# A change to a kernel

A Trainium2 kernel in raw Bass. Each change is traced through the code before it is run; then its result is given, and at the end why.

## The inputs

From the reference program:

~~~python
D_MODEL = 1024
BATCH = 1
SEQ = 512
DEPTH = 1
N_Q_HEADS = 8
N_KV_HEADS = 2
HEAD_DIM = 64
ATTN_WIDTH = N_Q_HEADS * HEAD_DIM
WINDOW = 128
BLOCK = 128
CONV_WIDTH = D_MODEL - ATTN_WIDTH
CONV_K = 3
QKV_COLS = (N_Q_HEADS + 2 * N_KV_HEADS) * HEAD_DIM
IN_COLS = QKV_COLS + 3 * CONV_WIDTH
N_EXPERTS = 32
TOP_K = 4
D_FF = D_MODEL
SWIGLU_ALPHA = 1.702
SWIGLU_LIMIT = 7.0
MOE_BLOCK = 128
EPS = 1e-5
kernel_name = "hymba_conv_swa_sink_alibi_moe"
_drawn_inputs = setup_inputs
def setup_inputs(seed: int = 0) -> dict:
    key = jax.random.key(seed)
    ks = jax.random.split(key, 16)
    f32 = jnp.float32
    nrm = lambda k, shape, scale: jax.random.normal(k, shape, f32) * scale
    return {
        'x': nrm(ks[0], (BATCH, SEQ, D_MODEL), 1.0),
        'g_mix': 1.0 + nrm(ks[1], (DEPTH, D_MODEL), 0.02),
        'w_in': nrm(ks[2], (DEPTH, D_MODEL, IN_COLS), D_MODEL ** -0.5),
        'conv_w': nrm(ks[3], (DEPTH, CONV_K, CONV_WIDTH), CONV_K ** -0.5),
        'sinks': nrm(ks[4], (DEPTH, N_Q_HEADS), 0.5),
        'g_attn_out': 1.0 + nrm(ks[5], (DEPTH, ATTN_WIDTH), 0.02),
        'g_conv_out': 1.0 + nrm(ks[6], (DEPTH, CONV_WIDTH), 0.02),
        'w_out': nrm(ks[7], (DEPTH, D_MODEL, D_MODEL), D_MODEL ** -0.5),
        'g_ffn': 1.0 + nrm(ks[8], (DEPTH, D_MODEL), 0.02),
        'w_router': nrm(ks[9], (DEPTH, D_MODEL, N_EXPERTS), D_MODEL ** -0.5),
        'b_router': nrm(ks[10], (DEPTH, N_EXPERTS), 0.01),
        'w1': nrm(ks[11], (DEPTH, N_EXPERTS, D_MODEL, 2 * D_FF), D_MODEL ** -0.5),
        'b1': nrm(ks[12], (DEPTH, N_EXPERTS, 2 * D_FF), 0.02),
        'w2': nrm(ks[13], (DEPTH, N_EXPERTS, D_FF, D_MODEL), D_FF ** -0.5),
        'b2': nrm(ks[14], (DEPTH, N_EXPERTS, D_MODEL), 0.02),
        'g_final': 1.0 + nrm(ks[15], (D_MODEL,), 0.02),
    }
def setup_inputs(seed=0):
    import zlib
    import numpy as np
    out = dict(_drawn_inputs(seed))
    spreads = {}
    factors = {'b1': 6.77, 'b2': 7.859, 'g_final': 2.865}
    for name, (base, spread) in spreads.items():
        noise = np.random.default_rng([zlib.crc32(name.encode()), seed]).standard_normal(out[name].shape)
        drawn = base * np.exp(spread * noise) if base else spread * noise
        out[name] = __import__('jax').numpy.asarray(drawn.astype(out[name].dtype))
    for name, factor in factors.items():
        out[name] = (out[name] * factor).astype(out[name].dtype)
    return out
~~~

## The kernel

This version passes the check below. Parts that the changes do not touch are left out, as marked.

~~~python
from contextlib import ExitStack
import concourse.bass as bass
from concourse import mybir
F32 = mybir.dt.float32
F32R = mybir.dt.float32r
BF16 = mybir.dt.bfloat16
I32 = mybir.dt.int32
U32 = mybir.dt.uint32
ALU = mybir.AluOpType
ACT = mybir.ActivationFunctionType
AX_X = mybir.AxisListType.X
P = 128
D = 1024
SEQ = 512
TB = SEQ // P
KT = D // P
# ... lines 17 to 24 left out
QKV_TILES = QKV // P
E = 32
TOPK = 4
FF = 1024
SLOT = 2 * FF
W2_SLOTS = 4
W2_K = KT // W2_SLOTS
PER = KT + W2_SLOTS
RING = 16
# ... lines 34 to 48 left out
QUARTER = P // 4
MANY = HALF + QUARTER
# ... lines 51 to 53 left out
OVF_W = 4
TURNS = (0, 2, 1, 3)
W_OUT_LATE = (3, 4, 5)
W_OUT_EARLY = tuple(c for c in range(KT) if c not in W_OUT_LATE)
W_OUT_ORDER = (0, 1, 2, 3, 6, 7, 4, 5)
W_OUT_PLACES = (6, 7, 4, 5, 0, 1, 2, 3)
def head_place(h):
    return (h % 2) * (HEADS // 2) + h // 2
def place_head(at):
    return (at % (HEADS // 2)) * 2 + at // (HEADS // 2)
def layer_kernel(nc, x, g_mix, w_in, conv_w, sinks, g_attn_out, g_conv_out, w_out,
                 g_ffn, w_router, b_router, w1, b1, w2, b2, g_final, out):
    ctx = ExitStack()
    with ctx:
        def sb(name, shape, dt=F32):
            return ctx.enter_context(nc.sbuf_tensor(name, shape, dt))
        def sb_r(name, shape, offset, dt=F32R):
            return nc.alloc_sbuf_tensor_at(name, shape, dt, offset=offset)
        def sem(name):
            return ctx.enter_context(nc.semaphore(name))
        h2_dram = nc.dram_tensor("h2_rows", (SEQ, D), F32).ap()
        list_dram = nc.dram_tensor("slot_list", (LIST_RANKS * E, 2), I32).ap()
        y_dram = nc.dram_tensor("expert_rows", (ROWS, D), F32).ap()
        ovf_dram = nc.dram_tensor("overflow_table", (OVF_ROWS, OVF_W), I32).ap()
        X = sb("X", [P, TB, D])
# ... lines 79 to 85 left out
        ring2 = sb("ring2", [P, W2_SLOTS * SLOT])
        ring2_r = sb_r("ring2_r", [P, W2_SLOTS * SLOT], nc.sbuf_base - W2_SLOTS * SLOT * 4)
# ... lines 88 to 96 left out
        iota_r = sb_r("iota_r", [P, P], nc.sbuf_base - KT * P * 4, F32)
        ones_row = sb_r("ones_row", [1, P], nc.sbuf_base - P * 4, F32)
        pick = sb_r("pick", [P, 2, TB, P], nc.sbuf_base - KT * P * 4 + P * 4, BF16)
# ... lines 100 to 103 left out
        bias_split = sb("bias_split", [3 * E, 2 * FF + D], BF16)
# ... lines 105 to 107 left out
        earlier = sb("earlier", [P, P], BF16)
        ones_bf = sb("ones_bf", [P, P], BF16)
# ... lines 110 to 126 left out
        logit = sb("logit", [P, 2, E])
# ... lines 128 to 130 left out
        top_x = sb("top_x", [P, TB, TOPK])
        rt_small = sb("rt_small", [P, TB, 4])
# ... lines 133 to 139 stand in the diff
        row_f = sb("row_f", [P, TB, TOPK])
        first_row = sb("first_row", [P, TB])
# ... lines 142 to 161 left out
        ps = ctx.enter_context(nc.psum_tensor("ps", [P, 8, 512], F32))
# ... lines 163 to 165 left out
        def weight_tile(m):
# ... lines 167 to 169 left out
            else:
                n, part = (m - QKV_TILES) // 3, (m - QKV_TILES) % 3
                c0 = (1, 2, 0)[part] * CW + n * P
                raw, low, at = w_conv_sb, w_lo_conv, ((n % 2) * 3 + part) * KT * P
# ... lines 174 to 176 left out
        bias_raw = ring1[0:3 * E, spare + HEADS * 2 * P:spare + HEADS * 2 * P + 2 * FF]
# ... lines 178 to 197 left out
        bias_parts = ((bias_raw, 0), (upper[0:3 * E, :], 2 * FF))
# ... lines 199 to 202 left out
        glu_c, lin_c, sig, act_v = (xnT[:, 2 * n:2 * n + 2, :].rearrange("p k t -> p (k t)") for n in range(4))
        def ring(r, n=1):
            return ring_a[:, r:r + n, :] if r < PER else ring_b[:, r - PER:r - PER + n, :]
        y_rows = ring1[:, :].rearrange("p (k t n) -> p k t n", t=TB, k=TOPK)
        X_SUM, X_STD, X_R, A_STD, C_STD, H_SUM, H_STD, H_R, F_SUM, F_STD, F_R = range(0, 11 * TB, TB)
        def width(view, big):
            return view[:, 0:HALF * KT + (QUARTER * KT if big else 0)]
        B_GLU, B_BOTH, B_LIN, B_Y, B_T = 0, 1, 2, 4, 6
        ps_glu = ps[:, B_GLU:B_BOTH + 1, :].rearrange("p b n -> p (b n)")
# ... lines 212 to 216 left out
        slot_in = [sem(f"slot_in{r}") for r in range(RING)]
        dve_step, act_step, pool_step = sem("dve_step"), sem("act_step"), sem("pool_step")
# ... lines 219 to 232 left out
        wout_hi, wout_lo, mix_hi, mix_lo = sem("wout_hi"), sem("wout_lo"), sem("mix_hi"), sem("mix_lo")
        oproj_done, x2_half, std2_ready, h2_ready = sem("oproj_done"), sem("x2_half"), sem("std2_ready"), sem("h2_ready")
# ... lines 235 to 241 stand in the diff
        slots_ready, sel_ready = sem("slots_ready"), sem("sel_ready")
        cur_copied, cur_ready = sem("cur_copied"), sem("cur_ready")
# ... lines 244 to 247 left out
        prod_ready, actv_ready, act_turned = sem("prod_ready"), sem("actv_ready"), sem("act_turned")
# ... lines 249 to 257 left out
        def w1_slot(i, k):
            return i * PER - W2_SLOTS + k if i else k
        def w2_slot(i, k):
            return (i + 1) * PER + W2_SLOTS + k if i < E - 1 else E * PER - W2_SLOTS + k
        arrived = {}
# ... lines 263 to 276 stand in the diff
            return 16 * sum(2 if BIG[i] and i >= STATIC else 1 for i in range(upto + 1))
        def scatters(parity, upto):
# ... lines 279 to 294 left out
        def _(sp):
# ... lines 296 to 329 left out
            for part, c in enumerate(W_OUT_LATE):
                sp.wait_ge(part_done, 3 * (CT - 1) + part + 1)
                load_w_out(c, wout_last if part else wout_late)
            for t in range(TB):
                sp.dma_start(X[:, t, :], x[0, t * P:(t + 1) * P, :]).then_inc(x_in[t], 16)
            def load_w1(e, k, r):
# ... lines 336 to 343 stand in the diff
                if i == 2:
                    sp.wait_ge(order_ready, 1)
                ids.append(sp.value_load(order_row[0:1, i:i + 1], min_val=0, max_val=E - 1))
                for k in range(0, KT, 2):
# ... lines 348 to 356 stand in the diff
                for n in slots:
                    e, k = divmod(n, KT)
# ... lines 359 to 364 left out
            load_first(6, 8)
            sp.wait_ge(oproj_done, 2 * TB)
# ... lines 367 to 380 stand in the diff
                for t in range(TB):
                    sp.dma_start(y_rows[:, k, t, :], y_dram_v[k][:, t, :]).then_inc(yrow_in[k][t], 16)
# ... lines 383 to 389 left out
            def load_overflow(o, i):
                e = sp.value_load(ovf_row[0:1, bass.ds(o * OVF_W, 1)], min_val=0, max_val=E - 1)
# ... lines 392 to 398 stand in the diff
                for k in range(TOPK - 1):
                    load_row(k)
# ... lines 401 to 408 left out
        def _(pe):
            mm = pe.matmul
            def turn_rows(src, bank):
                for k in range(KT):
                    ins = pe.transpose(ps[:, bank + k // 4, (k % 4) * P:(k % 4 + 1) * P],
                                       src[:, k * P:(k + 1) * P], ident[:, :])
# ... lines 415 to 419 left out
            def project(m, bank, done):
                pe.wait_ge(tile_hi, m + 1)
                _, low, high = weight_tile(m)
                for k in range(KT):
                    mm(ps[:, bank, :], high[:, k, :], xnT_hi[:, k, :], start=(k == 0), stop=False)
                if m == 0:
                    pe.wait_ge(xn_lo, 2 * TB)
                for k in range(KT):
                    mm(ps[:, bank, :], high[:, k, :], xnT_lo[:, :, k, :], start=False, stop=False)
                pe.wait_ge(tile_lo, m + 1)
                for k in range(KT):
                    ins = mm(ps[:, bank, :], low[:, k, :], xnT_hi[:, k, :], start=False, stop=(k == KT - 1))
# ... lines 432 to 441 left out
            def scores_of(n, g):
# ... lines 443 to 451 left out
                for j in range(2):
                    for odd in range(2):
                        h, half = GRP * g + 2 * j + odd, odd * HD
                        ins = mm(ps[:, 2 * g + odd, j * 2 * P + k0 * P:(j + 1) * 2 * P],
# ... lines 456 to 468 left out
            def attend(n):
# ... lines 470 to 476 left out
                for g in range(KV_HEADS):
                    for kb in range(k0, 2):
                        for odd in range(2):
                            at = odd * (HEADS // 2) + 2 * g
                            ins = mm(ps[odd * HD:(odd + 1) * HD, 6 + n % 2, 2 * g * P:2 * (g + 1) * P],
# ... lines 482 to 508 left out
            def out_parts(t, n, k):
                half, c = k // CT, k % CT
                rows, chunk = slice(t * P, (t + 1) * P), n * CT + k // 2
                return (ps[:, 2 * (t % 2) + half, :], mixT_hi[:, k, rows], (attnT_lo, convT_lo)[half][:, c, rows],
                        w_out_hi[:, W_OUT_PLACES[chunk], k % 2, :], w_out_lo[:, chunk, k % 2, :])
            def high_high(t):
                pe.wait_ge(mix_hi, t + 1)
                for k in range(KT):
# ... lines 517 to 519 left out
                    mm(bank, high, w_high, start=(k % CT == 0), stop=False)
            def low_high(t):
                pe.wait_ge(mix_lo, t + 1)
                for k in range(KT):
                    bank, _, low, w_high, _ = out_parts(t, 0, k)
                    mm(bank, low, w_high, start=False, stop=False)
            def high_low(t):
                for k in range(KT):
# ... lines 528 to 530 left out
                    ins = mm(bank, high, w_low, start=False, stop=(k % CT == CT - 1))
# ... lines 532 to 542 left out
            def out_proj(t, n, amid=None):
                if n == 0:
                    pe.wait_ge(mix_lo, t + 1)
                elif t == 0:
                    pe.wait_ge(wout_lo, KT)
                pe.wait_ge(x2_half, n * TB + t - 1)
                for k in range(KT):
# ... lines 550 to 552 left out
                    mm(bank, high, w_high, start=(k % CT == 0), stop=False)
                    mm(bank, high, w_low, start=False, stop=False)
                    ins = mm(bank, low, w_high, start=False, stop=(k % CT == CT - 1))
                ins.then_inc(oproj_done, 1)
            def group_sums():
                pe.wait_ge(osqs_ready, TB)
                pe.wait_ge(csqs_ready, 1)
                for half, src in enumerate((attn_sqs, conv_sq[:, 0, :])):
                    for t in range(TB):
                        ins = mm(ps[:, 4, half * TB + t:half * TB + t + 1], src[:, t * P:(t + 1) * P], ones_col[:, :],
                                 start=True, stop=True)
                ins.then_inc(sums_done, 1)
            def turn_h2(t):
                pe.wait_ge(h2_ready, 2 * (t + 1))
                if t == 0:
                    pe.wait_ge(gstd_ready, 1)
                else:
                    pe.wait_ge(h2T_a, t)
                    pe.wait_ge(h2T_b, t)
                turn_rows(normed[:, t % 2, :], 4).then_inc(h2_turned, 1)
            def router(t):
                pe.wait_ge(h2T_a, t + 1)
                pe.wait_ge(h2T_b, t + 1)
                if t == 0:
                    pe.wait_ge(small_in, 16 * 8)
                    pe.wait_ge(consts_ready, 3)
                elif t >= 2:
                    pe.wait_ge(chosen_ready, t - 1)
                logits = ps[:, 6, t % 2 * E:(t % 2 + 1) * E]
                mm(logits, ones_row[:, :], b_rt[:, :], start=True, stop=False)
                for k in range(KT):
                    ins = mm(logits, xnT[:, k, t * P:(t + 1) * P], w_rt[:, k, :],
                             start=False, stop=(k == KT - 1))
                ins.then_inc(logits_done, 1)
            def rank(t):
# ... lines 588 to 598 stand in the diff
            out_proj(2, 0)
            out_proj(3, 0)
            out_proj(0, 1)
            out_proj(1, 1)
            turn_h2(0)
# ... lines 604 to 616 stand in the diff
                for t in range(TB):
                    for part in range(2):
                        ins = mm(ps[:, 5, e:e + 1], pick[:, e, t, :], tok_value[:, t, part:part + 1],
                                 start=(t == 0 and part == 0), stop=(t == TB - 1 and part == 1))
            ins.then_inc(tok_summed, 1)
            mm(ps[0:E, 4, 0:1], chosen_cum[:, TB, :], ones_bf[:, 0:1], start=True, stop=True)
            mm(ps[0:E, 4, E:2 * E], ones_bf[:, 0:E], chosen_cum[:, TB, :], start=True, stop=True).then_inc(counts_done, 1)
            pe.wait_ge(sort_ready, 1)
            mm(ps[0:1, 5, 2 * E:3 * E], expert_no[:, :], in_place[:, :], start=True, stop=True)
            mm(ps[0:3 * E, 5, 3 * E:4 * E], ident_bf[:, :, :].rearrange("e s f -> e (s f)"), in_place[:, :], start=True, stop=True)
            mm(ps[:, 5, 4 * E:6 * E], ones_bf[0:E, :], diag[:, :, :].rearrange("e s f -> e (s f)"), start=True, stop=True).then_inc(order_done, 1)
            pe.wait_ge(nb_ready, 1)
            mm(ps[0:OVF_ROWS, 4, 6 * E:7 * E], ovf_nb16[:, :], upto[:, :], start=True, stop=True)
            mm(ps[0:OVF_ROWS, 4, 7 * E:8 * E], ovf_nb16[:, :], ident_bf[:, 0, :], start=True, stop=True).then_inc(prefix_done, 1)
# ... lines 631 to 635 left out
            def turn(src, big, done):
                for c in range(6 if big else 4):
                    ins = pe.transpose(ps[:, B_T + c // 4, c % 4 * P:(c % 4 + 1) * P], src[:, c * P:(c + 1) * P], ident[:, :])
# ... lines 639 to 641 left out
            def x_of_parts(k):
                return blockT[:, k % 4, k // 4 * HALF:(k // 4 + 1) * HALF], blockT[:, 4 + k % 2, k // 2 * QUARTER:(k // 2 + 1) * QUARTER]
            def turn_block(i):
# ... lines 645 to 647 left out
                elif i:
# ... lines 649 to 653 left out
            def turn_act_of(i):
                pe.wait_ge(actv_ready, i + 1)
                if i == E - 1:
                    pe.wait_ge(actT_ready, 2 * i)
# ... lines 658 to 663 stand in the diff
                        mm(ps[half * HALF:(half + 1) * HALF, b, :], bias_sel[:, parity, half * HALF:(half + 1) * HALF],
# ... lines 665 to 671 stand in the diff
                        r, done, value = slot(k)
                        pe.wait_ge(done, value)
                        for b, at in ((B_GLU, 0), (B_LIN, FF)):
                            for half in range(2):
                                ins = mm(ps[half * HALF:(half + 1) * HALF, b, :], x_of(k)[0], ring(r)[:, 0, at + half * 512:at + (half + 1) * 512],
                                         start=False, stop=(k == KT - 1))
# ... lines 678 to 686 stand in the diff
                    mm(ps[half * HALF:(half + 1) * HALF, bank, :], bias_sel[:, parity, half * HALF:(half + 1) * HALF],
                       bias_split[:, 2 * FF + half * 512:2 * FF + (half + 1) * 512], start=True, stop=False).then_inc(w2_begun, 1 if big else 3)
                for q in range(4 if big else 0):
                    mm(ps[q * QUARTER:(q + 1) * QUARTER, bank + 1, 0:256], bias_sel[:, parity, q * QUARTER:(q + 1) * QUARTER],
                       bias_split[:, 2 * FF + q * 256:2 * FF + (q + 1) * 256], start=True, stop=False,
                       tile_position=(0, q * QUARTER)).then_inc(w2_begun, 1)
                steps = [(s, j) for s in range(W2_SLOTS) for j in range(W2_K)]
                for at in range(0, len(steps), GROUP):
                    for s, j in steps[at:at + GROUP]:
                        r, done, value = slot(s)
                        if j == 0:
                            pe.wait_ge(done, value)
                        for half in range(2):
                            ins = mm(ps[half * HALF:(half + 1) * HALF, bank, :], actT[:, s % 2 * W2_K + j, s // 2 * HALF:(s // 2 + 1) * HALF],
                                     ring(r)[:, 0, j * D + half * 512:j * D + (half + 1) * 512], start=False, stop=((s, j) == steps[-1]))
                            if j == W2_K - 1 and not big:
                                ins.then_inc(slot_used, 3)
                    for s, j in steps[at:at + GROUP if big else at]:
                        for q in range(4):
                            ins = mm(ps[q * QUARTER:(q + 1) * QUARTER, bank + 1, 0:256], actT[:, 4 + j, s * QUARTER:(s + 1) * QUARTER],
                                     ring(slot(s)[0])[:, 0, j * D + q * 256:j * D + (q + 1) * 256], start=False, stop=((s, j) == steps[-1]),
                                     tile_position=(0, q * QUARTER))
                            if j == W2_K - 1:
# ... lines 710 to 718 left out
            def second_product(i, parity, bank):
                pe.wait_ge(actT_ready, 2 * (i + 1))
                w2_product(BIG[i], parity, lambda k: (w2_slot(i, k) % RING, *arrived[w2_slot(i, k)]), bank)
# ... lines 722 to 739 left out
            def overflow(o, i):
# ... lines 741 to 746 left out
                def slot(c):
                    return c, slot_in[spare_slot(c)], (o + 1) * 16 + landed[spare_slot(c)]
                w1_product(True, 0, slot, x_of_parts)
                pe.wait_ge(actv_ready, i + 1)
                turn(act_v, True, act_turned)
                pe.wait_ge(actT_ready, i * 2 + 2)
                w2_product(True, 0, lambda k: slot(KT + k), B_Y)
            overflow_blocks(pe, overflow_count(pe), overflow)
        @block.vector
        def _(dve):
            v = nc.vector
            chain = [0]
            def then(ins):
                chain[0] += 1
                ins.then_inc(dve_step, 1)
                dve.wait_ge(dve_step, chain[0])
            def norm(src, dst, gain, std_col, r_col, done):
                then(v.reciprocal(stat[:, r_col:r_col + 1], stat[:, std_col:std_col + 1]))
                return v.scalar_tensor_tensor(out=dst, in0=src, scalar=stat[:, r_col:r_col + 1], in1=gain,
# ... lines 766 to 770 left out
            def low_xn(t):
                for b in range(2):
                    dve.wait_ge(xn_hi, 2 * t + b + 1)
                    half = slice(4 * b, 4 * b + 4)
# ... lines 775 to 777 left out
            then(v.memset(chosen_cum[:, 0, :], 0.0))
# ... lines 779 to 787 left out
            def bias_rest(part):
                raw, at = bias_parts[part]
                cols = slice(at, at + raw.shape[1])
                dve.wait_ge(bias_hi, part + 1)
                v.tensor_tensor(bias_split[E:2 * E, cols], raw[E:2 * E, :], bias_split[E:2 * E, cols], ALU.subtract)
                v.tensor_tensor(raw[2 * E:3 * E, :], raw[2 * E:3 * E, :], bias_split[2 * E:3 * E, cols], ALU.subtract).then_inc(bias_res, 1)
            def bias_low(part):
                raw, at = bias_parts[part]
                cols = slice(at, at + raw.shape[1])
                dve.wait_ge(bias_mid, part + 1)
                v.tensor_tensor(bias_split[2 * E:3 * E, cols], raw[2 * E:3 * E, :], bias_split[2 * E:3 * E, cols], ALU.subtract).then_inc(biases_ready, 1)
# ... lines 799 to 822 left out
            def biased_scores(n, g):
# ... lines 824 to 831 left out
                else:
                    for odd in range(2):
                        at = slice(odd * GRP + 2 * g, odd * GRP + 2 * g + 2)
# ... lines 835 to 842 left out
            def low_mix(t):
                dve.wait_ge(mix_hi, t + 1)
                rows = slice(t * P, (t + 1) * P)
# ... lines 846 to 849 left out
            for n in range(TB):
# ... lines 851 to 862 left out
                if n < TB - 1:
                    for part in range(3):
                        low_tile(QKV_TILES + 3 * (n + 1) + part)
# ... lines 866 to 908 left out
            def residual(t, n):
# ... lines 910 to 914 left out
                v.scalar_tensor_tensor(out=xt, in0=ps[:, 2 * (t % 2) + 1, :], scalar=r_group[:, 1, t:t + 1],
                                       in1=xt, op0=ALU.mult, op1=ALU.add).then_inc(x2_half, 1)
            def second_norm(t):
                dve.wait_ge(std2_ready, t + 1)
                if t >= 2:
                    dve.wait_ge(h2_turned, t - 1)
                    dve.wait_ge(h2_stored, 16 * t)
                then(v.reciprocal(stat[:, H_R + t:H_R + t + 1], stat[:, H_STD + t:H_STD + t + 1]))
                by_pair = normed[:, t % 2, :].rearrange("p (s j q) -> p j s q", j=2, q=P)
                for j in range(2):
                    src, gain = (at.rearrange("p (s q j) -> p j s q", j=2, q=P)[:, j, :, :] for at in (X[:, t, :], gain_ffn[:, :]))
                    v.scalar_tensor_tensor(out=by_pair[:, j, :, :], in0=src, scalar=stat[:, H_R + t:H_R + t + 1], in1=gain,
                                           op0=ALU.mult, op1=ALU.mult).then_inc(h2_ready, 1)
            def turned_h2(t):
                dve.wait_ge(h2_turned, t + 1)
                v.tensor_copy(xnT[:, 4:8, t * P:(t + 1) * P],
                              ps[:, 5, :].rearrange("p (k t) -> p k t", k=4)).then_inc(h2T_b, 1)
            def select(t):
                b = t % 2
                dve.wait_ge(logits_done, t + 1)
                then(v.tensor_copy(logit[:, b, :], ps[:, 6, b * E:(b + 1) * E]))
                then(v.max(top8[:, t, :], logit[:, b, :]))
                v.tensor_scalar(rt_small[:, t, 0:1], top8[:, t, 0:1], -1.0, None, ALU.mult).then_inc(negtop_ready, 1)
                then(v.max_index(top8_i[:, b, :], top8[:, t, :], logit[:, b, :]))
                then(v.tensor_copy(top_e[:, t, :], top8_i[:, b, 0:TOPK]))
                then(v.tensor_tensor(onehot[:, t, :, :], iota_e[:, :].unsqueeze(1).to_broadcast([P, TOPK, E]),
                                     top_e[:, t, :].unsqueeze(2).to_broadcast([P, TOPK, E]), ALU.is_equal))
                with nc.allow_low_precision(reason="sums of zeros and ones, at most 4"):
                    then(v.tensor_reduce(chosen[:, t, :], onehot[:, t, :, :].rearrange("p k e -> p e k"), AX_X, ALU.add))
                    v.tensor_tensor(chosen_cum[:, t + 1, :], chosen_cum[:, t, :], chosen[:, t, :], ALU.add).then_inc(chosen_ready, 1)
            def gates(t):
# ... lines 946 to 960 stand in the diff
            low_w_out(4)
            low_w_out(5)
# ... lines 963 to 967 left out
            second_norm(0)
            residual(1, 1)
# ... lines 970 to 995 stand in the diff
            then(v.scalar_tensor_tensor(out=ovf_m[:, 0, :], in0=ps[0:E, 4, E:2 * E], scalar=float(E), in1=key_bonus[:, :], op0=ALU.mult, op1=ALU.add))
            then(v.scalar_tensor_tensor(out=col[KEY], in0=ps[0:E, 4, 0:1], scalar=float(E), in1=own_bonus[:, :], op0=ALU.mult, op1=ALU.add))
            then(v.tensor_scalar(ovf_m[:, 1, :], ovf_m[:, 0, :], col[KEY], None, ALU.is_gt))
            then(v.tensor_reduce(col[RANK], ovf_m[:, 1, :], AX_X, ALU.add))
            then(v.tensor_scalar(in_place[:, :], place_rank[:, :], col[RANK], None, ALU.is_equal))
# ... lines 1001 to 1007 left out
            then(v.scalar_tensor_tensor(out=col[COUNT], in0=col[SMALL], scalar=float(QUARTER), in1=col[COUNT], op0=ALU.mult, op1=ALU.add))
            then(v.tensor_scalar(col[BLOCKS], col[COUNT], float(MANY), None, ALU.is_gt))
            for n in range(2, -(-(SEQ + QUARTER) // MANY)):
# ... lines 1011 to 1021 left out
            def list_entries():
                by_place = where[:, 0:E].unsqueeze(1)
                eighths, quarters, moved, moved_q = (picked.rearrange("p t k e -> p (t k e)")[:, n * TB * E:(n + 1) * TB * E].rearrange("p (t e) -> p t e", t=TB) for n in range(4))
                then(v.tensor_copy(moved.bitcast(I32), ranks[:, :, :]))
# ... lines 1026 to 1029 left out
                v.scalar_tensor_tensor(out=eighths, in0=moved, scalar=-9.0, in1=ranks[:, :, :], op0=ALU.mult, op1=ALU.add)
                then(v.tensor_scalar(quarters, ranks[:, :, :], 7.0, float(HALF - 16), ALU.mult, ALU.add))
                v.scalar_tensor_tensor(out=moved, in0=ranks[:, :, :], scalar=float(HALF), in1=eighths, op0=ALU.is_lt, op1=ALU.mult)
                then(v.scalar_tensor_tensor(out=moved_q, in0=moved_q, scalar=-31.0, in1=quarters, op0=ALU.mult, op1=ALU.add))
                then(v.scalar_tensor_tensor(out=eighths, in0=ranks[:, :, :], scalar=float(HALF), in1=moved_q, op0=ALU.is_ge, op1=ALU.mult))
                then(v.scalar_tensor_tensor(out=quarters, in0=ranks[:, :, :], scalar=float(MANY), in1=eighths, op0=ALU.is_lt, op1=ALU.mult))
                then(v.scalar_tensor_tensor(out=moved, in0=moved, scalar=7.0, in1=ranks[:, :, :], op0=ALU.mult, op1=ALU.add))
                then(v.tensor_tensor(ranks[:, :, :], moved, quarters, ALU.add))
                then(v.scalar_tensor_tensor(out=ranks[:, :, :], in0=ranks[:, :, :], scalar=float(E), in1=by_place.to_broadcast([P, TB, E]),
                                            op0=ALU.mult, op1=ALU.add))
                then(v.tensor_tensor(picked[:, :, :, :], onehot[:, :, :, :], ranks[:, :, :].unsqueeze(2).to_broadcast([P, TB, TOPK, E]), ALU.mult))
# ... lines 1041 to 1048 left out
                v.tensor_tensor(entry[:, :, :, 0:1].rearrange("p t k w -> p t (k w)"), row_f[:, :, :], first_row[:, :].unsqueeze(2).to_broadcast([P, TB, TOPK]),
                                ALU.add).then_inc(entries_ready, 1)
            def overflow_table():
# ... lines 1052 to 1058 left out
                then(v.tensor_scalar(m[:, 0, :], iota_e[0:OVF_ROWS, :], f[:, 0:1], None, ALU.is_equal))
# ... lines 1060 to 1064 left out
                then(v.scalar_tensor_tensor(out=f[:, 1:2], in0=f[:, 5:6], scalar=-float(QUARTER), in1=f[:, 1:2], op0=ALU.mult, op1=ALU.add))
# ... lines 1066 to 1068 left out
            def clamped(i, big, used):
                dve.wait_ge(slot_used, used)
                v.tensor_scalar(width(glu_c, big), width(ps_glu, big), LIMIT, None, ALU.min).then_inc(glu_ready, 1)
                if not (isinstance(i, int) and i == 0):
                    dve.wait_ge(actv_ready, i)
                if big:
                    v.tensor_scalar(lin_c[:, 512:768], ps[:, B_BOTH, 256:512], LIMIT, -LIMIT, ALU.min, ALU.max)
                v.tensor_scalar(lin_c[:, 0:512], ps[:, B_LIN, :], LIMIT, -LIMIT, ALU.min, ALU.max).then_inc(lin_ready, 1)
            def product(i, big):
                dve.wait_ge(glu_ready, i + 1)
                dve.wait_ge(lin_ready, i + 1)
                v.scalar_tensor_tensor(out=width(lin_c, big), in0=width(lin_c, big), scalar=1.0, in1=width(glu_c, big),
                                       op0=ALU.add, op1=ALU.mult).then_inc(prod_ready, 1)
            def activated(i, big):
                dve.wait_ge(prod_ready, i + 1)
# ... lines 1084 to 1092 stand in the diff
            def elementwise(i, _parity):
                clamped(i, BIG[i], USES * (w1_slot(i, KT - 1) + 1))
# ... lines 1095 to 1135 left out
        def _(act):
            a = nc.scalar
            chain = [0]
            def then(ins):
                chain[0] += 1
                ins.then_inc(act_step, 1)
                act.wait_ge(act_step, chain[0])
            def row_std(src, junk, n, total, col, done):
                then(a.activation(junk, src, ACT.Square, accum_out=stat[:, total:total + 1]))
# ... lines 1145 to 1147 left out
            def high_tile(m):
                if m == 0:
                    act.wait_ge(qkv_in, 16 * KT // 2)
                elif 2 <= m < QKV_TILES:
                    act.wait_ge(proj_done, m - 1)
                elif m == QKV_TILES:
                    act.wait_ge(conv_in, 16 * KT)
                    act.wait_ge(proj_done, QKV_TILES)
                elif m >= QKV_TILES + 6:
# ... lines 1157 to 1174 left out
            def bias_high(part):
                raw, at = bias_parts[part]
                act.wait_ge((bias1_in, bias2_in)[part], 48)
                a.activation(bias_split[:, at:at + raw.shape[1]], raw, ACT.Copy).then_inc(bias_hi, 1)
            def bias_middle(part):
                raw, at = bias_parts[part]
                act.wait_ge(bias_res, part + 1)
                a.activation(bias_split[2 * E:3 * E, at:at + raw.shape[1]], raw[2 * E:3 * E, :], ACT.Copy).then_inc(bias_mid, 1)
# ... lines 1183 to 1199 left out
            for part in range(3):
                high_tile(QKV_TILES + part)
# ... lines 1202 to 1208 left out
            def high_w_out(order):
# ... lines 1210 to 1212 left out
                elif order == 2:
                    act.wait_ge(scores_read, 2 * TB)
                elif order == 3:
                    act.wait_ge(wout_late, 16)
                elif order == 4:
                    act.wait_ge(part_done, 3 * CT)
                elif order == 6:
# ... lines 1220 to 1222 left out
            def high_mix(t):
                act.wait_ge(o_ready, t + 1)
                act.wait_ge(convT_ready, CT)
                rows = slice(t * P, (t + 1) * P)
                a.activation(mixT_hi[:, 0:CT, rows], attnT[:, :, rows], ACT.Copy)
                a.activation(mixT_hi[:, CT:KT, rows], convT[:, :, rows], ACT.Copy).then_inc(mix_hi, 1)
            for n in range(TB):
                k0 = 0 if n else 1
                if n < TB - 1:
                    for part in range(3):
                        high_tile(QKV_TILES + 3 * (n + 1) + part)
# ... lines 1234 to 1268 left out
            def turned_h2(t):
                act.wait_ge(h2_turned, t + 1)
                a.activation(xnT[:, 0:4, t * P:(t + 1) * P], ps[:, 4, :].rearrange("p (k t) -> p k t", k=4),
                             ACT.Copy).then_inc(h2T_a, 1)
            def gate_exp(t):
                act.wait_ge(negtop_ready, t + 1)
                a.activation(top_x[:, t, :], top8[:, t, 0:TOPK], ACT.Exp, bias=rt_small[:, t, 0:1],
                             accum_out=rt_small[:, t, 1:2]).then_inc(gexp_ready, 1)
            def squares_h2(t):
                act.wait_ge(x2_half, TB + t + 1)
# ... lines 1279 to 1284 left out
            store_h2(0)
            squares_h2(1)
# ... lines 1287 to 1302 stand in the diff
                    a.activation(out[:, 4:6, :], ps[:, B_T + 1, 0:2 * P].rearrange("p (c t) -> p c t", c=2), ACT.Copy).then_inc(done, 1)
            def turned_rows(i, big):
# ... lines 1305 to 1308 left out
                else:
                    turned(blockT, big, rows_ready)
            def turned_act(i, big):
                act.wait_ge(act_turned, i + 1)
                turned(actT, big, actT_ready)
            def sigmoid(i, big):
                act.wait_ge(glu_ready, i + 1)
                if not (isinstance(i, int) and i == 0):
                    act.wait_ge(actv_ready, i)
                a.activation(width(sig, big), width(glu_c, big), ACT.Sigmoid, scale=ALPHA).then_inc(sig_ready, 1)
            def gated(big, parity, bank, gates):
                if big:
                    a.activation(gated_y[:, parity, 512:768], ps[:, bank + 1, 0:256], ACT.Copy, scale=gates[:, QUARTERS, 1:2].bitcast(F32))
                a.activation(gated_y[:, parity, 0:512], ps[:, bank, :], ACT.Copy, scale=gates[:, HALVES, 1:2].bitcast(F32)).then_inc(y_ready, 1)
            def result(i, parity, bank):
                act.wait_ge(slot_used, USES * (w2_slot(i, W2_SLOTS - 1) + 1))
                if i == 0:
                    act.wait_ge(slots_ready, 1)
                elif i >= 2:
# ... lines 1328 to 1359 left out
        def _(pool):
            g = nc.gpsimd
            chain = [0]
            def then(ins):
                chain[0] += 1
                ins.then_inc(pool_step, 1)
                pool.wait_ge(pool_step, chain[0])
            def keep_unless_zero(view, base, pattern, mult, fill):
                return g.affine_select(out=view, in_=view, compare_op=ALU.not_equal, fill=fill, base=base,
# ... lines 1369 to 1371 left out
            g.memset(ones_bf[:, :], 1.0)
            g.memset(earlier[:, :], 1.0)
# ... lines 1374 to 1391 left out
            then(g.affine_select(out=earlier[:, :], in_=earlier[:, :], compare_op=ALU.is_gt, fill=0.0, base=0,
# ... lines 1393 to 1407 left out
            for q in range(3, 0, -1):
                then(g.affine_select(out=quarter_col[:, :], in_=quarter_col[:, :], compare_op=ALU.is_ge, fill=q - 1.0, base=-q * QUARTER,
# ... lines 1410 to 1421 left out
            def select(parity, place):
                g.tensor_copy(bias_sel[:, parity, :], expert_sel[:, place].to_broadcast([3 * E, P])).then_inc(cur_ready, 1)
            for b in range(2):
                select(b, slice(b, b + 1))
# ... lines 1426 to 1436 left out
            g.iota(iota_r[:, MANY:P], [[1, P - MANY]], base=MANY - 1024, channel_multiplier=0, allow_small_or_imprecise_dtypes=True)
            g.iota(iota_r[:, HALF:MANY].rearrange("p (a b) -> p a b", b=8), [[1, 4], [4, 8]], base=HALF - 1024, channel_multiplier=0, allow_small_or_imprecise_dtypes=True)
            g.iota(iota_r[:, 0:HALF].rearrange("p (a b) -> p a b", b=8), [[1, 8], [8, 8]], base=-1024, channel_multiplier=0, allow_small_or_imprecise_dtypes=True).then_inc(consts_ready, 1)
# ... lines 1440 to 1449 left out
            def fetch_parts(lists, big, done):
                g.indirect_dma_start(gathered[:, 0:512], None, h2_halves, bass.IndirectOffsetOnAxis(lists[:, HALVES, 0:1], 0),
                                     bounds_check=last_half_token, oob_is_err=False).then_inc(done, 16)
                if big:
# ... lines 1454 to 1475 left out
            pool.wait_ge(entries_ready, TB + 1)
# ... lines 1477 to 1484 left out
            for q in range(4):
                g.dma_start(in_sbuf[q * QUARTER:(q + 1) * QUARTER, QUARTERS, :], list_rows[HALF:MANY, :]).then_inc(slots_in, 16)
# ... lines 1487 to 1494 left out
            def move(i, parity):
# ... lines 1496 to 1500 left out
                if 0 < i < E - 1:
                    pool.wait_ge(w2_begun, USES * i)
                    select(1 - parity, slice(i + 1, i + 2))
# ... lines 1504 to 1513 left out
            def overflow(o, i):
                base = pool.value_load(ovf_row[0:1, bass.ds(o * OVF_W + 1, 1)], min_val=0, max_val=LIST_RANKS - MANY)
                place = pool.value_load(ovf_row[0:1, bass.ds(o * OVF_W + 3, 1)], min_val=0, max_val=E - 1)
                own = list_dram.rearrange("(r e) w -> r e w", e=E)[:, bass.ds(place, 1), :].rearrange("r e w -> r (e w)")
                for h in range(2):
                    g.dma_start(cur_slot[h * HALF:(h + 1) * HALF, HALVES, :], own[bass.ds(base, HALF), :]).then_inc(cur_copied, 16)
                for q in range(4):
                    g.dma_start(cur_slot[q * QUARTER:(q + 1) * QUARTER, QUARTERS, :], own[bass.ds(base + HALF, QUARTER), :]).then_inc(cur_copied, 16)
# ... lines 1522 to 1528 left out
                select(0, bass.ds(place, 1))
# ... lines 1530 to 1540 left out
_INS = ["x", "g_mix", "w_in", "conv_w", "sinks", "g_attn_out", "g_conv_out", "w_out",
        "g_ffn", "w_router", "b_router", "w1", "b1", "w2", "b2", "g_final"]
# ... lines 1543 to 1557 left out
~~~

## The check

Each version is built for the chip and then run in the instruction-level simulator with its race detector on. The run must end, and the outputs must be finite and agree with the reference within bounds. A version can fail by a data race, a semaphore race, a deadlock, NaN or inf, wrong values, a read of memory that it has not written, or a refusal by the build. The simulator fills memory that was never written with NaN and refuses most reads of bytes that still belong to an earlier tile.

## Change 1, to the kernel above

~~~diff
--- before.py
+++ after.py
@@ -133,7 +133,7 @@
         chosen = sb("chosen", [P, TB, E], BF16)
         chosen_cum = sb("chosen_cum", [P, TB + 1, E], BF16)
         ranks = sb("ranks", [P, TB, E])
-        own_rank = sb("own_rank", [P, 2])
+        own_rank = sb("own_rank", [P, TB, 2])
         tok_value = sb("tok_value", [P, TB, 2], BF16)
         tok_static = sb("tok_static", [P, 2], I32)
         where = sb("where", [P, 2 * E])
@@ -235,7 +235,7 @@
         h2_turned, h2_stored, tokens_ready = sem("h2_turned"), sem("h2_stored"), sem("tokens_ready")
         h2T_a, h2T_b = sem("h2T_a"), sem("h2T_b")
         logits_done, negtop_ready, gexp_ready = sem("logits_done"), sem("negtop_ready"), sem("gexp_ready")
-        chosen_ready, rank_done, placed, entries_ready = sem("chosen_ready"), sem("rank_done"), sem("placed"), sem("entries_ready")
+        chosen_ready, rank_done, entries_ready = sem("chosen_ready"), sem("rank_done"), sem("entries_ready")
         pick_ready, tok_summed, sort_ready, order_done, order_ready = sem("pick_ready"), sem("tok_summed"), sem("sort_ready"), sem("order_done"), sem("order_ready")
         counts_done, nb_ready, prefix_done, ovf_ready, ovf_in = sem("counts_done"), sem("nb_ready"), sem("prefix_done"), sem("ovf_ready"), sem("ovf_in")
         list_written, slots_in, tok_ready = sem("list_written"), sem("slots_in"), sem("tok_ready")
@@ -263,14 +263,14 @@
         landed = [0] * RING
         for i in range(E + 1):
             firsts = [(w1_slot(i, k), 2) for k in range(0, KT, 2)] if i < E else []
-            firsts += [(w2_slot(i - 1, k), 1) for k in range(W2_SLOTS)] if i else []
+            firsts += [(w2_slot(i - 1, k), 2) for k in range(0, W2_SLOTS, 2)] if i else []
             for n, width_n in firsts:
                 landed[n % RING] += 16
                 for m in range(n, n + width_n):
                     arrived[m] = slot_in[n % RING], landed[n % RING]
         assert sorted(arrived) == list(range(E * PER))
         def spare_slot(c):
-            return c - c % 2 if c < KT else c
+            return c - c % 2
         def bigs(i):
             return sum(BIG[:i])
         def fetches(upto):
@@ -336,8 +336,8 @@
                 src = w1[0, e].rearrange("(s p j) n -> p s (j n)", p=P, j=2)
                 sp.dma_start(ring(r, 2).rearrange("p j n -> p (j n)"), src[:, k // 2, :]).then_inc(slot_in[r], 16)
             def load_w2(e, k, r):
-                src = w2[0, e].rearrange("(s p k) n -> p s (k n)", p=P, k=W2_K)
-                sp.dma_start(ring(r)[:, 0, :], src[:, k, :]).then_inc(slot_in[r], 16)
+                src = w2[0, e].rearrange("(s p j) n -> p s (j n)", p=P, j=2 * W2_K)
+                sp.dma_start(ring(r, 2).rearrange("p j n -> p (j n)"), src[:, k // 2, :]).then_inc(slot_in[r], 16)
             def wait_free(n):
                 sp.wait_ge(slot_used, USES * (n - RING + 1))
             def load(i, _parity):
@@ -348,9 +348,9 @@
                     n = w1_slot(i, k)
                     wait_free(n + 1)
                     load_w1(ids[i], k, n % RING)
-                for k in range(W2_SLOTS):
+                for k in range(0, W2_SLOTS, 2):
                     n = w2_slot(i - 1, k)
-                    wait_free(n)
+                    wait_free(n + 1)
                     load_w2(ids[i - 1], k, n % RING)
             ids = [0, 1]
             def load_first(*slots):
@@ -367,14 +367,14 @@
             load_first(4, 10)
             sp.wait_ge(rows_in, fetches(0))
             load_first(12)
-            for k in range(W2_SLOTS):
-                wait_free(w2_slot(0, k))
+            for k in range(0, W2_SLOTS, 2):
+                wait_free(w2_slot(0, k) + 1)
                 load_w2(0, k, w2_slot(0, k) % RING)
             for i in range(2, E):
                 load(i, i % 2)
-            for k in range(W2_SLOTS):
+            for k in range(0, W2_SLOTS, 2):
                 n = w2_slot(E - 1, k)
-                wait_free(n)
+                wait_free(n + 1)
                 load_w2(ids[E - 1], k, n % RING)
             y_dram_v = y_dram.rearrange("(t p k) n -> k p t n", p=P, k=TOPK)
             def load_row(k):
@@ -392,7 +392,7 @@
                 sp.wait_ge(slot_used, (o + E) * (PER * USES))
                 for k in range(0, KT, 2):
                     load_w1(e, k, k)
-                for k in range(W2_SLOTS):
+                for k in range(0, W2_SLOTS, 2):
                     load_w2(e, k, KT + k)
             def finish_overflow():
                 sp.wait_ge(all_scattered, 1)
@@ -588,11 +588,10 @@
                 pe.wait_ge(chosen_ready, t + 1)
                 if t == 0:
                     pe.wait_ge(consts_ready, 2)
-                else:
-                    pe.wait_ge(placed, t)
-                ins = mm(ps[:, 7, 0:E], earlier[:, :], chosen[:, t, :], start=True, stop=(t == 0))
+                own = ps[:, 7, t * E:(t + 1) * E]
+                ins = mm(own, earlier[:, :], chosen[:, t, :], start=True, stop=(t == 0))
                 if t:
-                    ins = mm(ps[:, 7, 0:E], ones_bf[:, :], chosen_cum[:, t, :], start=False, stop=True)
+                    ins = mm(own, ones_bf[:, :], chosen_cum[:, t, :], start=False, stop=True)
                 ins.then_inc(rank_done, 1)
             attend(TB - 1)
             out_first()
@@ -604,13 +603,13 @@
             out_proj(2, 1, lambda: router(0))
             turn_h2(1)
             out_proj(3, 1, lambda: router(1))
+            turn_h2(2)
+            router(2)
             rank(0)
-            turn_h2(2)
             rank(1)
-            router(2)
             turn_h2(3)
+            router(3)
             rank(2)
-            router(3)
             rank(3)
             pe.wait_ge(pick_ready, 2 * TB)
             for e in range(2):
@@ -658,6 +657,9 @@
                 else:
                     pe.wait_ge(rows_ready, 2 * (i + 2))
                 turn(act_v, BIG[i], act_turned)
+            def quarter_cols(view, q):
+                cols = view.rearrange("p (g s n j) -> p g s n j", g=2, s=2, j=2 * W2_K)
+                return cols[:, :, q // 2, :, q % 2 * W2_K:(q % 2 + 1) * W2_K]
             def w1_product(big, parity, slot, x_of):
                 for b, at in ((B_GLU, 0), (B_LIN, FF)):
                     for half in range(2):
@@ -665,7 +667,7 @@
                            bias_split[:, at + half * 512:at + (half + 1) * 512], start=True, stop=False)
                 for q in range(4 if big else 0):
                     mm(ps[q * QUARTER:(q + 1) * QUARTER, B_BOTH, :], bias_sel[:, parity, q * QUARTER:(q + 1) * QUARTER],
-                       bias_split[:, 0:2 * FF].rearrange("p (g n) -> p g n", g=2)[:, :, q * 256:(q + 1) * 256],
+                       quarter_cols(bias_split[:, 0:2 * FF], q),
                        start=True, stop=False, tile_position=(0, q * QUARTER))
                 for k0 in range(0, KT, GROUP):
                     for k in range(k0, k0 + GROUP):
@@ -678,9 +680,9 @@
                                 if b == B_LIN and not big:
                                     ins.then_inc(slot_used, 3)
                     for k in range(k0, k0 + GROUP if big else k0):
-                        w = ring(slot(k)[0])[:, 0, :].rearrange("p (g n) -> p g n", g=2)
+                        w = ring(slot(k)[0])[:, 0, :]
                         for q in range(4):
-                            mm(ps[q * QUARTER:(q + 1) * QUARTER, B_BOTH, :], x_of(k)[1], w[:, :, q * 256:(q + 1) * 256],
+                            mm(ps[q * QUARTER:(q + 1) * QUARTER, B_BOTH, :], x_of(k)[1], quarter_cols(w, q),
                                start=False, stop=(k == KT - 1), tile_position=(0, q * QUARTER)).then_inc(slot_used, 1 + q // 2)
             def w2_product(big, parity, slot, bank):
                 for half in range(2):
@@ -946,15 +948,17 @@
                 dve.wait_ge(gexp_ready, t + 1)
                 then(v.reciprocal(rt_small[:, t, 2:3], rt_small[:, t, 1:2]))
                 v.tensor_scalar(entry[:, t, :, 1:2].bitcast(F32), top_x[:, t, :].unsqueeze(2), rt_small[:, t, 2:3], None, ALU.mult).then_inc(entries_ready, 1)
-            def place(t):
-                dve.wait_ge(rank_done, t + 1)
-                if t == 0:
+            def place(first, end):
+                dve.wait_ge(rank_done, end)
+                if first == 0:
                     dve.wait_ge(consts_ready, 3)
-                then(v.scalar_tensor_tensor(out=own_rank[:, :], in0=chosen[:, t, 0:2], scalar=-1024.0, in1=ps[:, 7, 0:2],
+                tiles = slice(first, end)
+                then(v.scalar_tensor_tensor(out=own_rank[:, tiles, :], in0=chosen[:, tiles, 0:2], scalar=-1024.0,
+                                            in1=ps[:, 7, 0:TB * E].rearrange("p (t e) -> p t e", t=TB)[:, tiles, 0:2],
                                             op0=ALU.mult, op1=ALU.add))
-                for e in range(2):
-                    v.tensor_scalar(pick[:, e, t, :], iota_r[:, :], own_rank[:, e:e + 1], None, ALU.is_equal).then_inc(pick_ready, 1)
-                v.tensor_copy(ranks[:, t, :], ps[:, 7, 0:E]).then_inc(placed, 1)
+                for t in range(first, end):
+                    for e in range(2):
+                        v.tensor_scalar(pick[:, e, t, :], iota_r[:, :], own_rank[:, t, e:e + 1], None, ALU.is_equal).then_inc(pick_ready, 1)
             residual(0, 0)
             residual(1, 0)
             low_mix(3)
@@ -970,26 +974,23 @@
             turned_h2(0)
             second_norm(1)
             residual(2, 1)
+            turned_h2(1)
+            second_norm(2)
             select(0)
-            second_norm(2)
-            turned_h2(1)
+            select(1)
             residual(3, 1)
             turned_h2(2)
             second_norm(3)
-            select(1)
-            place(0)
-            place(1)
+            place(0, 2)
+            turned_h2(3)
             select(2)
-            turned_h2(3)
-            place(2)
-            gates(0)
-            gates(1)
-            gates(2)
             select(3)
-            place(3)
-            gates(3)
+            place(2, 4)
             dve.wait_ge(tok_summed, 1)
             v.tensor_scalar(tok_static[:, :], ps[:, 5, 0:2], 16384.0, None, ALU.add).then_inc(tok_ready, 1)
+            then(v.tensor_copy(ranks[:, :, :].rearrange("p t e -> p (t e)"), ps[:, 7, 0:TB * E]))
+            for t in range(TB):
+                gates(t)
             COUNT, KEY, RANK, PLACE, SMALL, MORE, BLOCKS = range(7)
             col = [sort_f[:, n:n + 1] for n in range(7)]
             dve.wait_ge(counts_done, 1)
@@ -1084,9 +1085,11 @@
                 dve.wait_ge(sig_ready, i + 1)
                 if not (isinstance(i, int) and i == 0):
                     dve.wait_ge(act_turned, i)
-                turned, a_in, b_in = width(act_v, big), width(lin_c, big), width(sig, big)
-                v.tensor_tensor(turned.rearrange("p (s k q) -> p s q k", k=W2_K, q=P), a_in.rearrange("p (s q k) -> p s q k", k=W2_K, q=P),
-                                b_in.rearrange("p (s q k) -> p s q k", k=W2_K, q=P), ALU.mult).then_inc(actv_ready, 1)
+                for part, n in ((slice(512, 768), W2_K), (slice(0, 512), 2 * W2_K))[0 if big else 1:]:
+                    turned, a_in, b_in = (view[:, part] for view in (act_v, lin_c, sig))
+                    ins = v.tensor_tensor(turned.rearrange("p (k q) -> p q k", k=n), a_in.rearrange("p (q k) -> p q k", k=n),
+                                          b_in.rearrange("p (q k) -> p q k", k=n), ALU.mult)
+                ins.then_inc(actv_ready, 1)
             def list_tokens():
                 dve.wait_ge(slots_in, 16 * 6)
                 v.tensor_scalar(slots[:, 2:4, :, 0:1], slots[:, 0:2, :, 0:1], 2, None, ALU.logical_shift_right).then_inc(tokens_ready, 1)
@@ -1287,16 +1290,14 @@
             turned_h2(0)
             store_h2(1)
             squares_h2(2)
+            turned_h2(1)
             store_h2(2)
-            turned_h2(1)
+            turned_h2(2)
             squares_h2(3)
-            turned_h2(2)
             store_h2(3)
-            gate_exp(0)
-            gate_exp(1)
             turned_h2(3)
-            gate_exp(2)
-            gate_exp(3)
+            for t in range(TB):
+                gate_exp(t)
             def turned(out, big, done):
                 a.activation(out[:, 0:4, :], ps[:, B_T, :].rearrange("p (c t) -> p c t", c=4), ACT.Copy).then_inc(done, 1 if big else 2)
                 if big:
~~~

### Trace

1. The hunks in order.
- `own_rank` grows to `[P, TB, 2]`.
- The semaphore `placed` is removed.
- `firsts` and `spare_slot`: w2 slots land in pairs on the even slot's `slot_in`.
- `load_w2` moves two ring slots in one DMA; its four callers step by 2, three with `wait_free(n + 1)`.
- `rank(t)` writes `ps[:, 7, t*E:(t+1)*E]` and loses `pe.wait_ge(placed, t)`.
- PE order becomes `turn_h2(2), router(2), rank(0), rank(1), turn_h2(3), router(3), rank(2), rank(3)`.
- `quarter_cols` is a new view for the bias and w1 moving operands into `B_BOTH`.
- `place(first, end)` handles two tiles; the `ranks` copy moves behind `tok_summed`.
- The VectorE order changes and `gates` moves to the end.
- `activated` becomes one or two instructions with new permutations.
- The ScalarE order changes, with all `gate_exp` last.

2. Ring slots. PER = 8 + 4 = 12. `w2_slot(0, 0)` = 12 + 4 = 16, ring 0; k = 2 gives 18, ring 2. `w2_slot(1, 0)` = 28, ring 12. `w2_slot(31, 0)` = 384 − 4 = 380, ring 12; 382 gives ring 14. Every n is even, so a pair never straddles r = 11/12 (`ring_a`/`ring_b`) nor wraps at 16. `wait_free(17)` asks for `USES * 2`, which is slots 0 and 1 consumed, the two that the pair overwrites. `arrived` maps n and n+1 to the same semaphore and value, and still covers all slots. In the overflow, c = 8..11 map to 8, 8, 10, 10, matching `load_w2(e, k, KT + k)` for k = 0, 2, one increment of 16 each. The counts agree.

3. Layout of w2, main rows. The new view gives row = S·512 + p·4 + J. Ring slot s, sub-block j holds J = (s%2)·2 + j with S = s//2. The matmul uses `actT[:, s % 2 * W2_K + j, s // 2 * HALF:...]`: chunk J, token columns of partition half S. In `act_v`, partition half S holds FF columns S·512 + c. The new permutation reads c = q·4 + k and writes position k·128 + q, so chunk J, row p is column S·512 + p·4 + J. That equals the w2 row.

4. Layout, quarter rows. `quarter_cols` splits 2048 as g=2, s=2, n=128, j=4 and keeps s = q//2, j in (q%2)·2..+2. Quarter q, position n·2 + jj holds FF column (q//2)·512 + n·4 + (q%2)·2 + jj. With n = `W2_K` the permutation puts it at jj·128 + n, chunk 4 + jj. The matmul pairs `actT[:, 4 + j, s * QUARTER:...]` with slot s, sub-block j: row (s//2)·512 + p·4 + (s%2)·2 + j. They match, and the bias takes the same view. The operand has free dims [2, 128, 2] = 512 elements, one bank, with partitions from dim 0 only. Its legality stands on those figures.

5. `activated`. For big, the slice 512:768 runs first and 0:512 last, and `actv_ready` is attached to the last. The two write disjoint columns of `act_v` and neither reads the other's output. The VectorE queue is strict FIFO, and one increment per call keeps the count i + 1.

6. Progress of the new orders. VectorE `turned_h2(1)` needs PE `turn_h2(1)`, which needs `second_norm(1)` and `h2T_a/b` ≥ 1, all issued earlier. `second_norm(2)` needs `h2_stored` ≥ 32 from `store_h2(1)`. `select(1)` needs `router(1)` inside `out_proj(3, 1)`, which needs ScalarE `turned_h2(1)`, behind `squares_h2(2)` (`x2_half` ≥ 7, from `residual(2, 1)`). `router(2)` needs `chosen_ready` ≥ 1 and `turned_h2(2)` on both engines. `turn_h2(3)` needs `second_norm(3)`, which needs `squares_h2(3)` and `store_h2(2)`. `place(0, 2)` needs `rank_done` ≥ 2, and `rank(1)` itself waits only for `select(1)`. `gates(t)` follows `gate_exp(t)`, which itself waits only for `select(t)`. The body of `store_h2` is left out. No cycle appears in the printed waits.

7. The removed `placed` wait. It kept `rank(t)` from writing bank 7 while `place(t-1)` read it. Does `rank(2)`, writing `ps[:, 7, 64:96]`, now overlap `place(0, 2)`, reading columns 0:2 and 32:34 of bank 7? The Trainium skill page "PSUM — Partial Sum Buffer" states that disjoint columns of one bank and quadrant still collide, so an order is required. `rank(2)` waits `chosen_ready` ≥ 3, raised by the last instruction of `select(2)`. On VectorE `place(0, 2)` comes before `select(2)`, and its PSUM read is wrapped in `then`, so it has completed before anything later issues. The wait on `chosen_ready` closes it. `place(2, 4)` waits `rank_done` ≥ 4, after the last PE write to bank 7.

8. Written-bits in bank 7. Each `rank(t)` opens with `start=True`, clearing the bank's bits but not its data, and for t ≥ 1 its second matmul follows directly onto the same columns. Earlier tiles' columns keep their data for the late copy. All 128 columns are written before `tensor_copy(ranks, ps[:, 7, 0:128])`, which follows `place(2, 4)`, and `then` orders it before `list_entries`. `own_rank[:, tiles, :]` is written under `then` before the `pick` reads; `pick_ready` reaches 8.

9. Bank 6 under the new orders. `router(t)` writes `ps[:, 6, t%2*32:...]`, and `select(t)` opens with `tensor_copy(logit, ps[:, 6, b*E:(b+1)*E])`. `router(t)` waits `chosen_ready` ≥ t − 1, which covers `select(t-2)` only. `select(t-1)` reads the same bank on all partitions and needs another link. Before the change: `turned_h2(1)` followed `select(0)` on VectorE, so `h2T_b` ≥ 2 put `router(1)` after it. `rank(1)` (`chosen_ready` ≥ 2) stood before `router(2)`, and `rank(2)` before `router(3)`.

10. After the change, trip by trip.
- `router(1)` waits `h2T_a`, `h2T_b` ≥ 2. `turned_h2(1)` now precedes `select(0)` on VectorE, so `h2T_b` = 2 says nothing about `select(0)`. `select(0)` waits `logits_done` ≥ 1 only and reads columns 0:32 while `router(1)` may write 32:64. The enclosing `out_proj(3, 1)` waits `x2_half` ≥ 4 + 3 − 1 = 6, from `residual(1, 1)`, also before `select(0)`. No printed wait links the two.
- `router(2)` waits `h2T_b` ≥ 3 from `turned_h2(2)`, which follows `select(1)`. This pair is ordered.
- `router(3)` waits `h2T_b` ≥ 4 from `turned_h2(3)`, which now precedes `select(2)`, and `chosen_ready` ≥ 2. `rank(2)` with its `chosen_ready` ≥ 3 has moved behind it. `select(2)` waits `logits_done` ≥ 3, reads columns 0:32 right after `turned_h2(3)`, and `router(3)` is released by that same instruction to write 32:64. The ScalarE link `h2T_a` ≥ 4 precedes every `gate_exp`, so it carries no order from `select(2)`.

11. Are these conflicts? The columns are disjoint, so values in a byte-exact model stay right and the accumulation group in each half is whole. By the same PSUM page, a TensorE write and a VectorE read on one bank and quadrant collide whatever the addresses, and the guard must be by bank. Both pairs are a PE write and a VectorE read of bank 6 with nothing between them.

12. Weighing. The ring, the layouts, the counts and bank 7 hold, and no deadlock shows. Bank 6 has two unordered pairs on every schedule: `router(1)` against `select(0)`, met first, and `router(3)` against `select(2)`. Lines 550 to 552, where `amid` is called, are left out. The forecast is a PSUM bank conflict reported by the race detector; a pass would need the detector to judge by bytes or by actual overlap in time.

Verdict before the run: it fails with a data race (chance of passing: 30 in 100).

### Result

The version failed with a data race.

~~~text
PsumBankConflict: PSUM bank conflict (core 0): PE WRITE(ps) and the earlier DVE READ(ps) both use PSUM bank 6, partitions 0-31, and nothing orders them: the earlier instruction is DVE instruction #167 and engine PE is only synchronized with DVE instructions through #163.
Prior Instruction I-7280 : DVE TensorCopy wait:S[logits_done]>=1 out=[dt.float32@logit_set:[[64, 128], [1, 32]]] in=[dt.float32@ps_set+3072:[[4096, 128], [1, 32]]]  update:S[dve_step]++1
Current Instruction I-2544 :  PE Matmult wait:S[h2T_b]>=2 out=[dt.float32@ps_set+3104:[[4096, 128], [1, 32]]] in=[dt.float32@b_rt_set:[[32, 1], [1, 32]], dt.float32@ones_row_58_set:[[128, 1], [1, 128]]] start_tensor_calc=True stop_tensor_calc=False tile_size=(32, 128) tile_position=(0, 0) 
~~~

## Trying a fix

Step 10 found it: `router(1)`'s Matmult (`h2T_b` ≥ 2, ps+3104) against `select(0)`'s TensorCopy, DVE #167 (`logits_done` ≥ 1, ps+3072), in bank 6; PE is synchronized only through #163. `router(3)` against `select(2)` shares the slip; the router must wait for the previous read.

~~~diff
--- before.py
+++ after.py
@@ -577,6 +577,6 @@
                     pe.wait_ge(small_in, 16 * 8)
                     pe.wait_ge(consts_ready, 3)
-                elif t >= 2:
-                    pe.wait_ge(chosen_ready, t - 1)
+                else:
+                    pe.wait_ge(negtop_ready, t)
                 logits = ps[:, 6, t % 2 * E:(t % 2 + 1) * E]
                 mm(logits, ones_row[:, :], b_rt[:, :], start=True, stop=False)
~~~

`select(t-1)` raises `negtop_ready` to t only after its bank 6 copy has completed under `then`, so all three later routers are ordered. The new risk is a deadlock: `select(0)` needs `second_norm(2)`, which rests on `residual(2, 1)` and `store_h2(1)`, not on `out_proj(3, 1)`; `select(2)` needs `rank(1)` and `turn_h2(3)`, both before `router(3)`. No cycle shows. A hidden fault in the late copy or the new layouts remains the main doubt. Chance of passing: 87 in 100.

The patched version passed the check.

The run found no race or deadlock in the simulator; the patched version was not run on a chip. The patch cures the fault: each later `router(t)` follows the bank 6 read of `select(t-1)`. It waits two instructions longer than the read: `max`, and the `tensor_scalar` that raises `negtop_ready`. The forecast's account of `second_norm(2)` leans on left-out lines of `store_h2` and `squares_h2`.

## Why change 1 failed

The deciding rule is in the Trainium skill page "PSUM — Partial Sum Buffer": two engines on one bank and quadrant need an order even at disjoint columns. Before the change `turned_h2(1)` followed `select(0)` on VectorE, so the wait of `router(1)` on `h2T_b` ≥ 2 covered the read. The change put `turned_h2(1)` before `select(0)`, and the wait no longer covers it.

On a chip (not run), an overlap in time would raise `PSUM_COLLISION` and could corrupt the logits read.

The trace in hindsight. Step 10 decided it, and it holds.

Step 7 is false in "after the last PE write to bank 7": it is the last `rank` write; `turn` with `big` later writes `B_T + c // 4` = 7 for c = 4, 5. The late `ranks` copy was not weighed against that; the patched version keeps it, and PE's wait on `sort_ready` likely orders it.

The result settles the doubt of step 12: for these two PSUM accesses the detector judges by bank and ordering, not by bytes. Steps 6 and 10 rested on left-out lines (`store_h2`, the `amid` call, the early `residual` calls). The `router(3)` pair was not reported; the run stopped earlier.

The passing run does not test alone the order that step 7 derives from `chosen_ready` ≥ 3: `router(3)`, which precedes `rank(2)` on PE, now waits `negtop_ready` ≥ 3, raised in `select(2)` after `place(0, 2)`.

To carry over. When instructions are reordered on an engine's queue, recheck each PSUM bank and quadrant that it shares with another engine, reads and writes alike, at the same or other columns: the order may have come from a semaphore raised by an unrelated instruction that used to stand after the read.
